# Bidirectional scan mixer with gated pooling and a routed expert layer

A Trainium2 kernel in raw Bass, and a series of changes to it. Each change is traced through the code, then its result is given.

The kernel projects 256 tokens into conv, gate, pooling and scan inputs, mixes them with a bidirectional grouped scan and a pooled branch, and then sends the tokens through a routed set of 32 experts taken two at a time. The sync engine streams weights through a ring of SBUF slots and later through expert slots. The tensor engine accumulates into eight PSUM banks, which the scalar and vector engines evacuate, while the GPSIMD engine does window sums and other work. Every cross-engine order is an explicit semaphore count, for example `pair_ready` for finished projections and `pair_act` or `pair_dve` for evacuated ones. The expert loop `pair` runs 16 times through `all_pairs`, and each trip computes gate, up and down products for its gathered tokens and scatters the result into the sums in `banks[0]` to `banks[3]`.

## The inputs

The reference program's inputs, by name, type and shape:

~~~text
x: float32 [1, 256, 1024]
c: float32 [1, 1024]
w_ada: float32 [1, 1024, 6144]
b_ada: float32 [1, 6144]
w_in: float32 [1, 1024, 9280]
conv_w: float32 [1, 5, 4096]
conv_b: float32 [1, 4096]
a_log_f: float32 [1, 32]
a_log_b: float32 [1, 32]
dt_bias_f: float32 [1, 32]
dt_bias_b: float32 [1, 32]
d_skip: float32 [1, 32]
ssd_norm_g: float32 [1, 2048]
w_ssd_out: float32 [1, 2048, 1024]
pool_w: float32 [1, 4, 256, 256]
pool_scale: float32 [1, 1024]
w_pool_out: float32 [1, 1024, 1024]
gate_b: float32 [1, 2048]
w_o: float32 [1, 1024, 1024]
ln1_g: float32 [1, 1024]
ln1_b: float32 [1, 1024]
router_wg: float32 [1, 1024, 4]
router_bg: float32 [1, 4]
router_we: float32 [1, 1024, 32]
router_be: float32 [1, 32]
exp_w_gate: float32 [1, 32, 1024, 512]
exp_w_up: float32 [1, 32, 1024, 512]
exp_w_down: float32 [1, 32, 512, 1024]
ln2_g: float32 [1, 1024]
ln2_b: float32 [1, 1024]
~~~

## The kernel

This version passes the check below. Parts that the changes do not touch are left out, as marked.

~~~python
from contextlib import ExitStack
import numpy as np
import concourse.bass as bass
from concourse import mybir
F32 = mybir.dt.float32
I32 = mybir.dt.int32
F32R = mybir.dt.float32r
ALU = mybir.AluOpType
ACT = mybir.ActivationFunctionType
AX = mybir.AxisListType
P = 128
T = 256
TT = T // P
D = 1024
KD = D // P
DI = 2 * D
NX = DI // P
GROUPS = 8
HPG = 4
HEADS = GROUPS * HPG
HD = 64
TAPS = 5
PAD = TAPS // 2
CH = 128
NC = T // CH
WINDOWS = (2, 4, 8, 16)
WMAX = max(WINDOWS) // 2
EG, EPG = 4, 8
NE = EG * EPG
HID = 512
KH = HID // P
C = 64
NPAIR = NE // 2
PASSES = T // C
ALPHA = 2.0 ** 0.25
EPS = 1e-5
CW = 512
BIG = 1.0e30
# ... lines 39 to 43 left out
CONST_COLS = dict(ident=P, tri_f=P, tri_b=P, strict=P, ones=P, every32=P, slot=PASSES * C, rev4=EG, rev8=EPG,
                  edge=len(WINDOWS) * 2 * WMAX)
PARAM_COLS = dict(conv_w=32 * TAPS, conv_b=32, norm_g=NX, pool_scale=KD, gate_b=2 * KD, b_ada=6 * KD, d_skip=NX,
                  c=KD, dt_bias=1, a_log=1)
def columns(widths):
    at, out = 0, {}
    for name, w in widths.items():
        out[name] = (at, at + w)
        at += w
    return out, at
CONST_AT, CONST_W = columns(CONST_COLS)
PARAM_AT, PARAM_W = columns(PARAM_COLS)
def build(nc, t_in, consts_d, params_d, router_b, out_d):
# ... lines 57 to 60 left out
    cs_d = nc.dram_tensor("cs_scratch", (2 * HEADS, T), F32, kind="Internal").ap()
    with ExitStack() as ctx:
        arena_start = -(-nc.sbuf_base // 32) * 32
        arena = ctx.enter_context(nc.sbuf_tensor("arena", [P, 53200], F32))
        banks = [ctx.enter_context(nc.psum_tensor(f"bank{i}", [P, 512], F32)) for i in range(8)]
        def sem(name):
            return ctx.enter_context(nc.semaphore(name))
        KB = 256
        def at(kb, *dims, parts=P):
            start, n = int(kb * KB), int(np.prod(dims))
            view = arena[0:parts, start:start + n]
            if len(dims) == 1:
                return view
            names = "abcd"[:len(dims)]
            return view.rearrange(f"p ({' '.join(names)}) -> p {' '.join(names)}", **dict(zip(names, dims)))
        def rounded(name, kb, *dims):
            whole = nc.alloc_sbuf_tensor_at(name, [P, *dims], F32R, offset=arena_start + int(kb * 1024))
            return whole[(slice(None),) * (len(dims) + 1)]
# ... lines 79 to 84 left out
        BT = at(64, GROUPS, T)
        CT = at(72, GROUPS, T)
# ... lines 87 to 96 left out
        UW = T + 2 * WMAX
# ... lines 98 to 105 left out
        CPAD = CH // 2
# ... lines 107 to 146 left out
        def const(name):
            a, b = CONST_AT[name]
            return consts[:, a:b]
        def param(name):
            a, b = PARAM_AT[name]
            return params[:, a:b]
# ... lines 153 to 156 left out
        PAIR_OF = {"B": 0, "C": 4, "x": 8, "z": 16, "u": 24, "g": 28}
        N_CONV = 16
        POOL_ORDER = (3, 2, 1, 0)
# ... lines 160 to 173 left out
            sem("scan_in"), sem("scan_done"), sem("dec_done"), sem("rows_done"), sem("cols_psum"), sem("cols_done"))
        pair_ready, pair_act, pair_dve = sem("pair_ready"), sem("pair_act"), sem("pair_dve")
        conv_steps, conv_silu = sem("conv_steps"), sem("conv_silu")
        b_copied, steps_ready = sem("b_copied"), sem("steps_ready")
        ssd_a, tok_copied, cb_masked, cexp_ready, exp_ready = (sem("ssd_a"), sem("tok_copied"), sem("cb_masked"),
                                                               sem("cexp_ready"), sem("exp_ready"))
        x_scaled, c_scaled, scores_ready, states_psum, states_sb, y_psum, y_out = (
            sem("x_scaled"), sem("c_scaled"), sem("scores_ready"), sem("states_psum"), sem("states_sb"),
            sem("y_psum"), sem("y_out"))
        pool_sums, pool_diff, gates_ready, z_silu, yg_ready, sq_ready = (
            sem("pool_sums"), sem("pool_diff"), sem("gates_ready"), sem("z_silu"), sem("yg_ready"), sem("sq_ready"))
        gvar_psum, gvar_sb, grstd_ready, grstd_psum, yn_ready, mix_ready = (
            sem("gvar_psum"), sem("gvar_sb"), sem("grstd_ready"), sem("grstd_psum"), sem("yn_ready"),
            sem("mix_ready"))
        xh2_ready, h2_psum, h2_act, h2_dve, lg_psum, ln_gb_used = (
            sem("xh2_ready"), sem("h2_psum"), sem("h2_act"), sem("h2_dve"), sem("lg_psum"), sem("ln_gb_used"))
        rt_dve, rt_act, mask_ready, rank_psum, rank_ready = (
            sem("rt_dve"), sem("rt_act"), sem("mask_ready"), sem("rank_psum"), sem("rank_ready"))
        sel_weighted, sel_ready, gather_half, xe_ready, gate_psum, up_psum, hs_ready, hm_ready = (
            sem("sel_weighted"), sem("sel_ready"), sem("gather_half"), sem("xe_ready"), sem("gate_psum"),
            sem("up_psum"), sem("hs_ready"), sem("hm_ready"))
        selT_psum, selT_sb, hT_psum, hT_sb, yd_psum, y0_sb, y1_sb, scattered = (
            sem("selT_psum"), sem("selT_sb"), sem("hT_psum"), sem("hT_sb"), sem("yd_psum"), sem("y0_sb"),
            sem("y1_sb"), sem("scattered"))
        so_full, wo_full = [sem(f"so_full{i}") for i in range(2)], [sem(f"wo_full{i}") for i in range(2)]
        conv_first = sem("conv_first")
        split_ready, h_split = sem("split_ready"), sem("h_split")
        w_hi_ready, h_hi_ready = sem("w_hi_ready"), sem("h_hi_ready")
        out_ready, alpha_ident_ready, x1_used = (sem("out_ready"), sem("alpha_ident_ready"), sem("x1_used"))
        passes_ready, more_full, more_free, more_sel, more_gathered, more_xe = (
            sem("passes_ready"), sem("more_full"), sem("more_free"), sem("more_sel"), sem("more_gathered"),
            sem("more_xe"))
        more_gate_up, more_hs, more_hm, more_turned, more_turned_sb, more_down, more_ysb = (
            sem("more_gate_up"), sem("more_hs"), sem("more_hm"), sem("more_turned"), sem("more_turned_sb"),
            sem("more_down"), sem("more_ysb"))
        pool_chain, act_chain, dve_chain = sem("pool_chain"), sem("act_chain"), sem("dve_chain")
        loads = []
        def cols_of(w, c0, n=2 * P):
            return w[:, c0:c0 + n].rearrange("(k p) n -> p k n", p=P)
        def add_ada(j):
            for i in (2 * j, 2 * j + 1):
                loads.append(("ada", i, cols_of(w_ada, 256 * i), (ada_partial, i + 1)))
# ... lines 216 to 218 left out
        for kind, base, n in (("B", B0, 4), ("C", C0, 4), ("x", XBC0, 8), ("z", Z0, 8), ("u", U0, 4), ("g", G0, 8)):
            for i in range(n):
                splits.append(len(loads))
                loads.append((kind, i, cols_of(w_in, base + 256 * i), (pair_ready, PAIR_OF[kind] + i + 1)))
                if kind in "xz" and i % 2:
                    add_ada(4 + i // 2 + (4 if kind == "z" else 0))
        loads.append(("pool_w", 0, t_in["pool_w"][0].rearrange("g (k p) n -> p (g k) n", p=P), (pair_ready, POUT0)))
        for j in range(4):
            loads.append(("pool_out", j, cols_of(t_in["w_pool_out"][0], 256 * j), (pair_ready, POUT0 + j + 1)))
        index_of = {(k, i): n for n, (k, i, _, _) in enumerate(loads)}
        slot_of = [n % 5 if n <= index_of["g", 0] else n % 3 for n in range(len(loads))]
        turn = [slot_of[:n + 1].count(slot_of[n]) for n in range(len(loads))]
        before = [max((m for m in range(n) if slot_of[m] == slot_of[n]), default=None) for n in range(len(loads))]
        def ring_slot(n):
            return at(ring_kb[slot_of[n]], KD, 2 * P)
        def wait_loaded(eng, n):
            eng.wait_ge(ring_full[slot_of[n]], 16 * turn[n])
        def loaded(eng, key):
            wait_loaded(eng, index_of[key])
            return ring_slot(index_of[key])
        def ssd_out_slot(j):
            return at(so_kb[j % 2], NX, 2 * P)
        def w_o_slot(hf):
            return at(wo_kb[hf], KD, CW)
        def chain(eng, s):
            n = [0]
            def link(ins):
                n[0] += 1
                ins.then_inc(s, 1)
                eng.wait_ge(s, n[0])
            return link
        def moe_src(e, m):
            w = (w_gate, w_up, w_down)[m // 2]
            return w[bass.ds(e + m % 2, 1)].rearrange("o (k p) n -> p (o k) n", p=P)
        def moe_slot(n):
            return at(moe_kb[n % 8], *((KD, CW) if n % 6 < 4 else (KH, D)))
        def moe_loaded(eng, it, q0, m):
            n = 6 * q0 + m
            eng.wait_ge(moe_full[n % 8], 48 * it + 16 * (n // 8 + 1))
            return moe_slot(n)
        def moe_used(eng, it, n):
            q0, kind = n // 6, (n % 6) // 2
            if kind == 0:
                eng.wait_ge(gate_psum, 4 * it + q0 + 1)
            elif kind == 1:
                eng.wait_ge(up_psum, 4 * it + q0 + 1)
            else:
                eng.wait_ge(yd_psum, 8 * it + 2 * q0 + 2)
        def all_pairs(eng, body):
            body(0, 0)
            body(0, 1)
            with eng.Fori(0, 3) as it:
                for u in range(4):
                    body(it, 2 + u)
            body(0, 14)
            body(0, 15)
        N_STEPS = 2 * (TAPS - 1)
        def tile_of(p):
            return NX + 2 * p if p < PAIR_OF["x"] else 2 * (p - PAIR_OF["x"])
        def conv_dst(p):
            if p < 4:
                return BT[:, 2 * p:2 * p + 2, :]
            if p < 8:
                return CT[:, 2 * (p - 4):2 * (p - 4) + 2, :]
            return xT[:, 2 * (p - 8):2 * (p - 8) + 2, :]
        def further_passes(eng, step):
            eng.wait_ge(passes_ready, 1)
            passes = eng.value_load(passes_i[0:1, 0:1], min_val=1, max_val=PASSES)
            with eng.If(passes > 1):
                with eng.Fori(1, passes) as b:
                    with eng.Fori(0, NPAIR) as q:
                        step(b, q, NPAIR * (b - 1) + q)
        block = ctx.enter_context(nc.Block())
        @block.sync
        def _(sp):
            def moe_load(it, n):
                e = 8 * it + 2 * (n // 6)
                sp.dma_start(moe_slot(n), moe_src(e, n % 6)).then_inc(moe_full[n % 8], 16)
            sp.dma_start(params, params_d).then_inc(in_params, 16)
            sp.dma_start(consts, consts_d).then_inc(in_consts, 16)
            for n, (kind, i, src, _) in enumerate(loads):
                if n == 2:
                    sp.dma_start(xtmp, x_tok_d).then_inc(in_x, 16)
                if before[n] is not None:
                    sp.wait_ge(*loads[before[n]][3])
                sp.dma_start(ring_slot(n), src).then_inc(ring_full[slot_of[n]], 16)
                if kind == "pool_out" and i == 1:
                    sp.wait_ge(y_psum, GROUPS)
                    sp.wait_ge(pair_ready, MIX0)
                    for j in range(2):
                        moe_load(0, j)
            def ssd_out_load(j):
                w = t_in["w_ssd_out"][0]
                sp.dma_start(ssd_out_slot(j), cols_of(w, 256 * j)).then_inc(so_full[j % 2], 16)
            ssd_out_load(0)
            sp.wait_ge(gvar_psum, 1)
            moe_load(0, 2)
            sp.wait_ge(pair_ready, SOUT0)
            ssd_out_load(1)
            for hf in range(2):
                sp.dma_start(w_o_slot(hf), cols_of(t_in["w_o"][0], hf * CW, CW)).then_inc(wo_full[hf], 16)
            for j in (2, 3):
                sp.wait_ge(pair_ready, SOUT0 + j - 1)
                ssd_out_load(j)
            sp.wait_ge(pair_ready, SOUT0 + 3)
            for n in (3, 4):
                moe_load(0, n)
            sp.wait_ge(pair_ready, WO0)
            moe_load(0, 5)
            sp.wait_ge(pair_ready, N_PAIRS)
            for n in range(6, 8):
                moe_load(0, n)
# ... lines 331 to 337 left out
            def reload(b, q, n):
                sp.wait_ge(more_free, n + 1)
                for m in range(6):
                    sp.dma_start(moe_slot(m), moe_src(2 * q, m)).then_inc(more_full, 16)
            further_passes(sp, reload)
            for t in range(TT):
                for n in range(2):
                    cs = slice(n * 512, (n + 1) * 512)
                    sp.wait_ge(out_ready, 2 * t + n + 1)
                    sp.dma_start(out_tok_d[:, t, cs], x1[:, t, cs]).then_inc(out_stored, 16)
            sp.wait_ge(out_stored, 32 * TT)
        @block.gpsimd
        def _(pool):
# ... lines 351 to 369 left out
            def load_decay(g):
                for d in range(2):
                    h0 = d * HEADS + g * HPG
                    pool.dma_start(decay[g % 3][:, d], cs_d[h0:h0 + HPG, :].unsqueeze(0).to_broadcast([P, HPG, T]))\
                        .then_inc(in_decay[g % 3], 16)
            holds = [None] * len(psum_buf)
            n_sums = [0]
            def window_sums(o):
                w = POOL_ORDER[o]
                for i in range(2):
                    if o or i:
                        pool.wait_ge(pool_sums, 2 * o + i)
                    lo, hi = 1, UW
                    for s in range(w + 1):
                        n = n_sums[0] % 3
                        n_sums[0] += 1
                        if holds[n] is not None:
                            pool.wait_ge(pool_diff, holds[n] + 1)
                            holds[n] = None
                        if s == 0:
# ... lines 390 to 399 left out
                        else:
                            ins.then_inc(pool_sums, 1)
                            holds[n] = 2 * o + i
            load_decay(0)
# ... lines 404 to 406 left out
            for g in range(GROUPS):
# ... lines 408 to 432 left out
                if g == 5:
                    pool.wait_ge(pair_act, PAIR_OF["g"])
                    pool.wait_ge(ada_full, 12)
                if g >= 5:
# ... lines 437 to 449 left out
        def _(act):
# ... lines 451 to 458 left out
            def sqrt_of(n):
                act.wait_ge(var_ready, n + 1)
                act.activation(stat[:, 24 + n:25 + n], stat[:, 16 + n:17 + n], ACT.Sqrt).then_inc(rstd_ready, 1)
# ... lines 462 to 474 left out
            def leading(m):
                if m < len(splits):
                    n = splits[m]
                    wait_loaded(act, n)
                    if m >= 2:
                        act.wait_ge(*loads[splits[m - 2]][3])
                    act.activation(w_hi[m % 2], ring_slot(n), ACT.Copy).then_inc(w_hi_ready, 1)
            leading(0)
# ... lines 483 to 491 left out
            act.activation(row[4], row[3], ACT.Ln).then_inc(dt_act, 1)
            def copy_pair(p, dst):
                act.wait_ge(pair_ready, p + 1)
                act.activation(dst, banks[p % 3][:, :].rearrange("p (a t) -> p a t", a=2), ACT.Copy)\
                   .then_inc(pair_act, 1)
            def silu_pair(p):
                act.wait_ge(conv_steps, N_STEPS * (p + 1))
                act.activation(conv_dst(p), conv_dst(p), ACT.Silu).then_inc(conv_silu, 1)
            act.wait_ge(zeros_done, 1)
            for p in range(N_CONV):
# ... lines 502 to 504 left out
                leading(p + 2)
                act.wait_ge(pair_act, p + 1)
                for i in range(2):
                    m, a = tile_of(p) + i, PARAM_AT["conv_b"][0] + tile_of(p) + i
                    last = act.activation(conv_dst(p)[:, i, :], stage[p % 3][:, i, 0:T], ACT.Identity,
                                          scale=conv_w[:, m, 0:1], bias=params[:, a:a + 1])
                last.then_inc(conv_first, 1)
                if p == 6:
                    act.wait_ge(scan_done, 1)
                    act.activation(row[5][0:HEADS, 0:CH], row[6][0:HEADS, 0:CH], ACT.Exp, scale=-1.0,
                                   bias=row[6][0:HEADS, CH - 1:CH])
                    act.activation(row[5][HEADS:2 * HEADS, 0:CH], row[6][HEADS:2 * HEADS, CH:T], ACT.Exp, scale=-1.0,
                                   bias=row[6][HEADS:2 * HEADS, CH:CH + 1]).then_inc(dec_done, 1)
                if p >= 1:
                    silu_pair(p - 1)
# ... lines 520 to 531 left out
            def carried_exps(g):
                act.wait_ge(in_decay[g % 3], 32 * (g // 3 + 1))
                if g >= 2:
                    act.wait_ge(y_psum, g - 1)
                act.activation(cexp[g % 2][:, 0], decay[g % 3][:, 0, :, CH:T], ACT.Exp)
                act.activation(cexp[g % 2][:, 1], decay[g % 3][:, 1, :, 0:CH], ACT.Exp).then_inc(cexp_ready, 1)
            def inner_exps(g):
                act.wait_ge(steps_ready, g + 1)
                e = decay[g % 3][:, :, :, :]
                act.activation(e, e, ACT.Exp).then_inc(exp_ready, 1)
            def group_states(g):
                act.wait_ge(states_psum, g + 1)
                if g >= 2:
                    act.wait_ge(y_psum, g - 1)
                act.activation(st[g % 2], banks[5][:, :].rearrange("p (d n) -> p d n", d=2),
                               ACT.Copy).then_inc(states_sb, 1)
            def silu_z(i):
                act.wait_ge(pair_act, PAIR_OF["z"] + 2 * i + 2)
                act.activation(zT[:, 4 * i:4 * i + 4, :], zT[:, 4 * i:4 * i + 4, :], ACT.Silu).then_inc(z_silu, 1)
            def square_y(i):
                act.wait_ge(yg_ready, i + 1)
                act.activation(xT[:, 4 * i:4 * i + 4, :], zT[:, 4 * i:4 * i + 4, :], ACT.Square).then_inc(sq_ready, 1)
            for j in range(10):
                for p in (16 + 2 * j, 17 + 2 * j):
                    if p < PAIR_OF["u"]:
                        t0 = 2 * (p - PAIR_OF["z"])
                        copy_pair(p, zT[:, t0:t0 + 2, :])
                    elif p < PAIR_OF["g"]:
                        t0 = 2 * (p - PAIR_OF["u"])
                        copy_pair(p, uT[:, t0:t0 + 2, WMAX:WMAX + T])
                    else:
                        t0 = 2 * (p - PAIR_OF["g"])
                        copy_pair(p, gT[:, t0:t0 + 2, :])
                    leading(p + 2)
                    if p % 2 == 0 and 1 <= j <= GROUPS:
                        inner_exps(j - 1)
                if j < GROUPS:
                    group_copies(j)
                if 1 <= j <= GROUPS:
                    group_states(j - 1)
                if j < GROUPS:
                    carried_exps(j)
                if 3 <= j <= 6:
                    silu_z(j - 3)
                if 6 <= j <= 8:
                    square_y(j - 6)
            square_y(3)
            act.wait_ge(pair_act, MIX0)
            for k in range(2 * KD):
                a = PARAM_AT["gate_b"][0] + k
                last = act.activation(gT[:, k, :], gT[:, k, :], ACT.Sigmoid, bias=params[:, a:a + 1])
            last.then_inc(gates_ready, 1)
            for o, w in enumerate(POOL_ORDER):
                p = MIX0 + o
                act.wait_ge(pair_ready, p + 1)
                for i in range(2):
                    k = 2 * w + i
                    a = PARAM_AT["pool_scale"][0] + k
                    last = act.activation(uT[:, k, 0:T], banks[p % 3][:, i * T:(i + 1) * T], ACT.Identity,
                                          scale=params[:, a:a + 1])
                last.then_inc(pair_act, 1)
            act.wait_ge(gvar_sb, 1)
            act.activation(rs, vtmp, ACT.Sqrt).then_inc(grstd_ready, 1)
            act.wait_ge(y_out, GROUPS)
            act.dma_start(ln_g, t_in["ln1_g"].to_broadcast([P, D])).then_inc(in_ln, 16)
            act.dma_start(ln_b, t_in["ln1_b"].to_broadcast([P, D])).then_inc(in_ln, 16)
            act.wait_ge(pair_ready, SOUT0)
            act.dma_start(x1, x_tok_d).then_inc(in_resid, 16)
            act.wait_ge(grstd_psum, 1)
# ... lines 601 to 618 left out
            def gathered(it, q0):
                for half in range(2):
                    act.wait_ge(gather_half, 8 * it + 2 * q0 + half + 1)
                    for i in range(4):
                        k = 4 * half + i
                        last = act.activation(xe[q0 % 2][:, k, :], banks[4 + half][:, i * P:(i + 1) * P], ACT.Identity,
                                              scale=sc2p[:, k:k + 1], bias=modc[:, 3 * KD + k:3 * KD + k + 1])
                    last.then_inc(xe_ready, 1)
            def pair(it, q0):
                act.wait_ge(gate_psum, 4 * it + q0 + 1)
                if q0:
                    act.wait_ge(hm_ready, 4 * it + q0)
                act.activation(hs, banks[6][:, :], ACT.Silu).then_inc(hs_ready, 1)
                if q0 != NPAIR - 1:
                    gathered(it, q0 + 1)
# ... lines 634 to 648 left out
        def _(pe):
# ... lines 650 to 659 left out
            def ada_whole(j):
                pe.wait_ge(ada_sb_ready, j + 1)
                if j // 2 in (2, 5):
                    last = pe.matmul(banks[7][:, :], every32, ada_sb, start=True, stop=True)
                else:
                    for i in range(4):
                        last = pe.transpose(banks[7][:, i * P:(i + 1) * P], ada_sb[:, i * P:(i + 1) * P], ident)
                last.then_inc(ada_full, 1)
# ... lines 668 to 690 left out
            def bank_of(p):
                if p >= 3:
                    if p - 3 < POUT0:
                        pe.wait_ge(pair_act, p - 2)
                    else:
                        pe.wait_ge(pair_dve, p - 2 - POUT0)
                return banks[p % 3]
            def project(p, w, k_tiles, src):
                bank = bank_of(p)
                for i in range(2):
                    c0 = i * P
                    for k in range(k_tiles):
                        last = pe.matmul(bank[:, i * T:(i + 1) * T], w[:, k, c0:c0 + P], src(k), start=(k == 0),
                                         stop=(k == k_tiles - 1))
                last.then_inc(pair_ready, 1)
            def project_split(p):
                pe.wait_ge(split_ready, p + 1)
                lo, hi = w_lo[slot_of[splits[p]]], w_hi[p % 2]
                bank = bank_of(p)
                for i in range(2):
                    cs = slice(i * P, (i + 1) * P)
                    for k in range(KD):
                        for n, (a, b) in enumerate(((lo, h_hi), (hi, h_lo), (hi, h_hi))):
                            last = pe.matmul(bank[:, i * T:(i + 1) * T], a[:, k, cs], b[:, k, :],
                                             start=(k == 0 and n == 0), stop=(k == KD - 1 and n == 2))
                last.then_inc(pair_ready, 1)
            def group_a(g):
                pe.wait_ge(conv_silu, PAIR_OF["x"] + g + 1)
# ... lines 719 to 791 left out
            for o, g in enumerate(POOL_ORDER):
                pe.wait_ge(pool_diff, 2 * o + 2)
                project(MIX0 + o, w[:, 2 * g:2 * g + 2, :], 2, lambda k: uT[:, 2 * g + k, WMAX:WMAX + T])
            pe.wait_ge(sq_ready, 4)
            for hh in range(2):
                for i in range(2):
# ... lines 798 to 800 left out
            last.then_inc(gvar_psum, 1)
            pe.wait_ge(pair_act, POUT0)
            for j in range(4):
                w = loaded(pe, ("pool_out", j))
                if j == 3:
                    pe.wait_ge(grstd_ready, 1)
                    for hh in range(2):
                        for q in range(4):
                            last = pe.matmul(banks[(5, 6, 7, 3)[q]][:, hh * T:(hh + 1) * T],
                                             every32[32 * q:32 * q + 32, :], rs[32 * q:32 * q + 32, hh, :],
                                             start=True, stop=True)
                    last.then_inc(grstd_psum, 1)
                project(POUT0 + j, w, KD, lambda k: uT[:, k, 0:T])
            pe.wait_ge(yn_ready, 1)
            for j in range(4):
                pe.wait_ge(so_full[j % 2], 16 * (j // 2 + 1))
                project(SOUT0 + j, ssd_out_slot(j), NX, lambda k: zT[:, k, :])
            pe.wait_ge(mix_ready, 4)
            for t in range(TT):
                for hf in range(2):
                    pe.wait_ge(wo_full[hf], 16)
                    w = w_o_slot(hf)
                    bank = bank_of(WO0 + 2 * t + hf)
                    for k in range(KD):
                        last = pe.matmul(bank[:, :], gT[:, k, t * P:(t + 1) * P], w[:, k, :], start=(k == 0),
                                         stop=(k == KD - 1))
                    last.then_inc(pair_ready, 1)
            def router(t):
                pe.wait_ge(xh2_ready, t + 1)
# ... lines 830 to 842 left out
            def start_sums(t):
                for n in range(2):
                    last = pe.matmul(banks[2 * t + n][:, :], alpha_ident, x1[:, t, n * 512:(n + 1) * 512], start=True,
                                     stop=False, skip_group_check=True)
                last.then_inc(x1_used, 1)
# ... lines 848 to 850 left out
            start_sums(0)
            router(1)
            start_sums(1)
            pe.wait_ge(mask_ready, 1)
            pe.matmul(banks[5][:, 0:NE], strict, msk[:, 0, :], start=True, stop=True)
            pe.matmul(banks[5][:, NE:2 * NE], ones, msk[:, 0, :], start=True, stop=False)
            pe.matmul(banks[5][:, NE:2 * NE], strict, msk[:, 1, :], start=False, stop=True)
            pe.matmul(banks[5][:, 2 * NE:3 * NE], ones, msk[:, 0, :], start=True, stop=False)
            pe.matmul(banks[5][:, 2 * NE:3 * NE], ones, msk[:, 1, :], start=False, stop=True).then_inc(rank_psum, 1)
            def gather(it, q0):
                pe.wait_ge(sel_ready, 4 * it + q0 + 1)
                for half in range(2):
                    for i in range(4):
                        k = 4 * half + i
                        for t in range(TT):
                            last = pe.matmul(banks[4 + half][:, i * P:(i + 1) * P], xh2[:, t, k * P:(k + 1) * P],
                                             sel[q0 % 2][:, t, :], start=(t == 0), stop=(t == TT - 1))
                    last.then_inc(gather_half, 1)
            gather(0, 0)
            def pair(it, q0):
                q, b = 4 * it + q0, q0 % 2
                pe.wait_ge(xe_ready, 8 * it + 2 * q0 + 2)
                if q0:
                    pe.wait_ge(y0_sb, q)
                for m, bank, done in ((0, banks[6], gate_psum), (2, banks[7], up_psum)):
                    if m == 2 and q0:
                        pe.wait_ge(y1_sb, q)
                    w = [moe_loaded(pe, it, q0, m + e) for e in range(2)]
                    for k in range(KD):
                        for e in range(2):
                            last = pe.matmul(bank[e * C:(e + 1) * C, :], xe[b][:, k, e * C:(e + 1) * C], w[e][:, k, :],
                                             start=(k == 0), stop=(k == KD - 1))
                    last.then_inc(done, 1)
                if q0 != NPAIR - 1:
                    if q0:
                        pe.wait_ge(hT_sb, q)
                        pe.wait_ge(selT_sb, q)
                    gather(it, q0 + 1)
                    pe.wait_ge(xe_ready, 8 * it + 2 * q0 + 4)
                pe.wait_ge(sel_weighted, q + 1)
                for t in range(TT):
                    last = pe.transpose(banks[5][:, t * P:(t + 1) * P], selw[b][:, t, :], ident)
                last.then_inc(selT_psum, 1)
                pe.wait_ge(hm_ready, q + 1)
                for k in range(KH):
                    last = pe.transpose(banks[4][:, k * P:(k + 1) * P], hm[:, k * P:(k + 1) * P], ident)
                last.then_inc(hT_psum, 1)
                pe.wait_ge(hT_sb, q + 1)
                w = [moe_loaded(pe, it, q0, 4 + e) for e in range(2)]
                for n in range(2):
                    for k in range(KH):
                        for e in range(2):
                            last = pe.matmul(banks[6 + n][e * C:(e + 1) * C, :], hTs[:, k, e * C:(e + 1) * C],
                                             w[e][:, k, n * CW:(n + 1) * CW], start=(k == 0), stop=(k == KH - 1))
                    last.then_inc(yd_psum, 1)
                pe.wait_ge(selT_sb, q + 1)
                for n in range(2):
                    pe.wait_ge((y0_sb, y1_sb)[n], q + 1)
                    for t in range(TT):
                        last = pe.matmul(banks[2 * t + n][:, :], selT[b][:, t * P:(t + 1) * P], ysb[b][:, n, :],
                                         start=False, stop=(q0 == NPAIR - 1), skip_group_check=True)
                last.then_inc(scattered, 1)
            all_pairs(pe, pair)
            def further(b, q, n):
                pe.wait_ge(more_sel, 2 * n + 2)
# ... lines 916 to 948 left out
                last.then_inc(more_free, 1)
            pe.wait_ge(scattered, NPAIR)
            pe.transpose(banks[4][:, 0:P], ident, ident).then_inc(more_free, 1)
            further_passes(pe, further)
        @block.vector
        def _(dve):
            link = chain(dve, dve_chain)
            def norm_stats(halves, n):
                bn = stat[:, 32:44].rearrange("p (a b) -> p a b", a=2)
                for i in range(2):
                    last = dve.bn_stats(bn[:, i, :], halves[i])
                link(last)
                link(dve.bn_aggr(stat[:, 2 * n:2 * n + 2], stat[:, 32:44]))
                link(dve.tensor_scalar(stat[:, 50:51], stat[:, 2 * n + 1:2 * n + 2], EPS, None, ALU.add))
                dve.reciprocal(stat[:, 16 + n:17 + n], stat[:, 50:51]).then_inc(var_ready, 1)
            def normalise(dst, src, n):
                dve.wait_ge(rstd_ready, n + 1)
                return dve.tensor_scalar(dst, src, stat[:, 2 * n:2 * n + 1], stat[:, 24 + n:25 + n], ALU.subtract,
                                         ALU.mult)
            def centre_scale(dst, src, gain, n):
                return dve.scalar_tensor_tensor(out=dst, in0=src, scalar=stat[:, 2 * n:2 * n + 1], in1=gain,
                                                op0=ALU.subtract, op1=ALU.mult)
            def scale_shift(dst, shift, n):
                dve.wait_ge(rstd_ready, n + 1)
                return dve.scalar_tensor_tensor(out=dst, in0=dst, scalar=stat[:, 24 + n:25 + n], in1=shift,
                                                op0=ALU.mult, op1=ALU.add)
            dve.wait_ge(silu_c_ready, 1)
            dve.tensor_copy(c32, silu_c.unsqueeze(2).to_broadcast([P, KD, 32])).then_inc(c32_ready, 1)
            def ada_copy(j):
                dve.wait_ge(ada_partial, 2 * j + 2)
                if j:
                    dve.wait_ge(ada_full, j)
                dve.tensor_copy(ada_sb, banks[7][:, :]).then_inc(ada_sb_ready, 1)
            def ada_finish(j):
# ... lines 983 to 991 left out
                a = PARAM_AT["b_ada"][0] + 4 * j
                dve.tensor_tensor(dst, dst, params[:, a:a + 4], ALU.add).then_inc(ada_done, 1)
            for j in range(4):
                if j == 0:
# ... lines 996 to 1016 left out
            def split(m):
                if m < len(splits):
                    n = splits[m]
                    dve.wait_ge(w_hi_ready, m + 1)
                    dve.tensor_tensor(w_lo[slot_of[n]], ring_slot(n), w_hi[m % 2].bitcast(F32), ALU.subtract)\
                       .then_inc(split_ready, 1)
# ... lines 1023 to 1042 left out
            def conv(p):
                dve.wait_ge(conv_first, p + 1)
                m0, n0 = tile_of(p), N_STEPS * p
                for k in range(1, TAPS):
# ... lines 1047 to 1089 left out
            def group_scores(g):
                dve.wait_ge(exp_ready, g + 1)
                dve.wait_ge(cb_masked, g + 1)
                for d in range(2):
                    e = decay[g % 3][:, d]
                    last = dve.tensor_tensor(e, e, cbm[:, d].rearrange("p c l -> p (c l)").unsqueeze(1).to_broadcast(
                        [P, HPG, T]), ALU.mult)
                last.then_inc(scores_ready, 1)
            def group_out(g):
                dve.wait_ge(y_psum, g + 1)
                for i in range(2):
                    k = 2 * g + i
                    a = PARAM_AT["d_skip"][0] + k
                    last = dve.scalar_tensor_tensor(out=xT[:, k, :], in0=xT[:, k, :], scalar=params[:, a:a + 1],
                                                    in1=banks[3][:, i * T:(i + 1) * T], op0=ALU.mult, op1=ALU.add)
                last.then_inc(y_out, 1)
            def pool_mean(o):
                w = POOL_ORDER[o]
                for i in range(2):
                    n = 2 * w + i
                    dve.wait_ge(pool_sums, 2 * o + i + 1)
                    buf = (sum(2 * (v + 1) for v in POOL_ORDER[:o]) + (i + 1) * (w + 1) - 1) % 3
                    s = psum_buf[buf][:, WMAX:WMAX + T]
# ... lines 1113 to 1116 left out
                    dve.scalar_tensor_tensor(out=u, in0=s, scalar=1.0 / WINDOWS[w], in1=u, op0=ALU.mult,
                                             op1=ALU.subtract).then_inc(pool_diff, 1)
            def gate_y(i):
                dve.wait_ge(y_out, 2 * i + 2)
                dve.wait_ge(z_silu, i + 1)
                dve.tensor_tensor(zT[:, 4 * i:4 * i + 4, :], xT[:, 4 * i:4 * i + 4, :], zT[:, 4 * i:4 * i + 4, :],
                                  ALU.mult).then_inc(yg_ready, 1)
            for j in range(10):
                if j <= 4:
# ... lines 1126 to 1137 left out
                if j >= 6:
                    pool_mean(j - 6)
                if j >= 2:
                    group_out(j - 2)
                if j < GROUPS:
                    group_steps(j)
                if 5 <= j <= 7:
                    gate_y(j - 5)
            gate_y(3)
            dve.wait_ge(gates_ready, 1)
            def gate_pool(j):
                p = POUT0 + j
                dve.wait_ge(pair_ready, p + 1)
                g = gT[:, KD + 2 * j:KD + 2 * j + 2, :]
                dve.tensor_tensor(g, banks[p % 3][:, :].rearrange("p (a t) -> p a t", a=2), g,
                                  ALU.mult).then_inc(pair_dve, 1)
            dve.wait_ge(gvar_psum, 1)
            link(dve.tensor_scalar(vtmp, banks[4][:, :].rearrange("p (a t) -> p a t", a=2), 1.0 / 256, EPS, ALU.mult,
                                   ALU.add))
# ... lines 1157 to 1168 left out
            for j in range(4):
                p = SOUT0 + j
                dve.wait_ge(pair_ready, p + 1)
                g = gT[:, 2 * j:2 * j + 2, :]
                dve.tensor_tensor(g, banks[p % 3][:, :].rearrange("p (a t) -> p a t", a=2), g,
                                  ALU.mult).then_inc(pair_dve, 1)
                dve.wait_ge(pair_dve, p - POUT0 + 1)
                dve.tensor_tensor(g, g, gT[:, KD + 2 * j:KD + 2 * j + 2, :], ALU.add).then_inc(mix_ready, 1)
            dve.tensor_scalar(alpha_ident, ident, ALPHA, None, ALU.mult).then_inc(alpha_ident_ready, 1)
            dve.wait_ge(in_ln, 32)
            dve.wait_ge(in_resid, 16)
            for t in range(TT):
                for hf in range(2):
                    p, cs = WO0 + 2 * t + hf, slice(hf * 512, (hf + 1) * 512)
                    dve.wait_ge(pair_ready, p + 1)
                    dve.tensor_tensor(tmp_row[:, cs], banks[p % 3][:, :], grow[:, 0, cs], ALU.mult)\
                       .then_inc(pair_dve, 1)
# ... lines 1186 to 1196 left out
                norm_stats([x1[:, t, 0:512], x1[:, t, 512:D]], 3 + 2 * t)
                normalise(xh2[:, t, :], x1[:, t, :], 3 + 2 * t).then_inc(xh2_ready, 1)
                dve.wait_ge(h2_psum, 2 * t + 2)
                for k in range(4, 8):
# ... lines 1201 to 1204 left out
            def small(a, n, *dims):
                v = r_t[:, a:a + TT * n]
                return v.rearrange("p (t n) -> p t n", t=TT) if not dims else \
                    v.rearrange("p (t g e) -> p t g e", t=TT, g=dims[0])
            def over(v, n):
                return v.to_broadcast([P, TT, n])
# ... lines 1211 to 1221 left out
            def first_max(onehot, values, maximum, tie, tie_max, rev, n):
                link(dve.tensor_tensor(tie, values, over(maximum, n), ALU.is_equal))
                link(dve.tensor_tensor(tie, tie, rev.unsqueeze(1).to_broadcast([P, TT, n]), ALU.mult))
                link(dve.tensor_reduce(tie_max, tie, AX.X, ALU.max))
                link(dve.tensor_tensor(onehot, tie, over(tie_max, n), ALU.is_equal))
# ... lines 1227 to 1272 left out
            def select(it, q0):
                if q0 >= 2:
                    dve.wait_ge(gather_half, 8 * it + 2 * q0 - 2)
                    dve.wait_ge(sel_weighted, 4 * it + q0 - 1)
                dve.tensor_tensor(sel[q0 % 2].rearrange("p t (e j) -> p t e j", e=2),
# ... lines 1278 to 1281 left out
            select(0, 0)
            select(0, 1)
            def pair(it, q0):
                q, b = 4 * it + q0, q0 % 2
                dve.wait_ge(up_psum, q + 1)
                dve.wait_ge(hs_ready, q + 1)
                if q0:
                    dve.wait_ge(hT_psum, q)
                dve.tensor_tensor(hm, banks[7][:, :], hs, ALU.mult).then_inc(hm_ready, 1)
                dve.wait_ge(selT_psum, q + 1)
                if q0 >= 2:
                    dve.wait_ge(scattered, q - 1)
                dve.tensor_copy(selT[b], banks[5][:, 0:T]).then_inc(selT_sb, 1)
                dve.wait_ge(hT_psum, q + 1)
                if q0:
                    dve.wait_ge(yd_psum, 2 * q)
                dve.tensor_copy(hTs, banks[4][:, :].rearrange("p (k n) -> p k n", k=KH)).then_inc(hT_sb, 1)
                for n, done in enumerate((y0_sb, y1_sb)):
                    dve.wait_ge(yd_psum, 2 * q + n + 1)
                    dve.tensor_tensor(ysb[b][:, n, :], banks[6 + n][:, :], grow[:, 1, n * 512:(n + 1) * 512],
                                      ALU.mult).then_inc(done, 1)
                if q0 < NPAIR - 2:
                    select(it, q0 + 2)
            all_pairs(dve, pair)
            dve.wait_ge(scattered, NPAIR)
            def further(b, q, n):
                dve.wait_ge(more_free, n + 1)
# ... lines 1309 to 1317 left out
                dve.wait_ge(more_hs, n + 1)
                dve.tensor_tensor(hm, banks[7][:, :], hs, ALU.mult).then_inc(more_hm, 1)
                dve.wait_ge(more_turned, n + 1)
                dve.tensor_copy(selT[0], banks[5][:, 0:T])
                dve.tensor_copy(hTs, banks[4][:, :].rearrange("p (k n) -> p k n", k=KH)).then_inc(more_turned_sb, 1)
                dve.wait_ge(more_down, n + 1)
                for half in range(2):
# ... lines 1325 to 1358 left out
    def cols(v):
        return v.reshape(-1, P).T
    def rows(f, b):
        out = np.zeros((P, 1), np.float32)
        out[0:HEADS, 0], out[HEADS:2 * HEADS, 0] = f, b
        return out
# ... lines 1365 to 1372 left out
STREAMED = ["x", "w_ada", "b_ada", "w_in", "pool_w", "w_pool_out", "w_ssd_out", "w_o", "ln1_g", "ln1_b", "router_wg",
            "router_we", "exp_w_gate", "exp_w_up", "exp_w_down", "ln2_g", "ln2_b"]
def kernel(**inputs):
# ... lines 1376 to 1383 left out
    t = {k: nc.dram_tensor(f"in_{k}", a.shape, F32, kind="ExternalInput").ap() for k, a in arrays.items()}
    out = nc.dram_tensor("out", inp["x"].shape, F32, kind="ExternalOutput").ap()
# ... lines 1386 to 1389 left out
~~~

## The check

Each version is built for the chip and then run in the instruction-level simulator with its race detector on. The run must end, and the outputs must be finite and agree with the reference within bounds. A version can fail by a data race (a PSUM bank conflict among them), a semaphore race, a deadlock, NaN or inf, wrong values, a read of memory that it has not written, or a refusal by the build. The simulator fills memory that was never written with NaN and refuses most reads of bytes that still belong to an earlier tile.

## Change 1, to the kernel above

~~~diff
--- before.py
+++ after.py
@@ -1144,7 +1144,7 @@
                 if 5 <= j <= 7:
                     gate_y(j - 5)
             gate_y(3)
-            dve.wait_ge(gates_ready, 1)
+            dve.wait_ge(pair_act, MIX0)
             def gate_pool(j):
                 p = POUT0 + j
                 dve.wait_ge(pair_ready, p + 1)
~~~

The change makes the vector engine wait for `pair_act` at `MIX0` instead of `gates_ready` before `gate_pool`. Two things are to be checked: whether the `pair_ready` wait in `gate_pool` orders the Sigmoid writes to the upper half of `gT` before its reads, and whether the loop over `SOUT0 + j` reads the lower half of `gT` only after its Sigmoid writes.

The Sigmoid loop writes all 16 rows of `gT` and stands on the scalar engine before the pool loop, whose four trips each end in `last.then_inc(pair_act, 1)`. Pairs 0 to 35 bring `pair_act` to `MIX0`, 36, and the pool trips bring it to `POUT0`, 40. The tensor engine passes `pe.wait_ge(pair_act, POUT0)` before any `project(POUT0 + j, ...)`, and `gate_pool` awaits the `pair_ready` count of that projection. The Trainium skill's PSUM page calls the ScalarE queue strict FIFO, and eight pool activations follow the last Sigmoid before the count is 40. The new wait at 36 counts copies only, yet the `pair_ready` wait puts rows 8 to 15 behind their Sigmoids.

The loop over `SOUT0 + j` waits for `pair_ready` at `p + 1` before it reads rows `2 * j` and `2 * j + 1`. The tensor engine issues `project(SOUT0 + j, ...)` after all four `POUT0` projections, so it has passed the same `pair_act` wait at 40. Rows 0 to 7 are therefore also finished when they are read.

Verdict: it passes the check.

Result: the version passed the check.

## Change 2, to the kernel above

~~~diff
--- before.py
+++ after.py
@@ -576,11 +576,6 @@
                 if 6 <= j <= 8:
                     square_y(j - 6)
             square_y(3)
-            act.wait_ge(pair_act, MIX0)
-            for k in range(2 * KD):
-                a = PARAM_AT["gate_b"][0] + k
-                last = act.activation(gT[:, k, :], gT[:, k, :], ACT.Sigmoid, bias=params[:, a:a + 1])
-            last.then_inc(gates_ready, 1)
             for o, w in enumerate(POOL_ORDER):
                 p = MIX0 + o
                 act.wait_ge(pair_ready, p + 1)
~~~

The change removes the scalar engine's in-place Sigmoid over `gT`, with the `pair_act` wait before it and the `gates_ready` increment after it. Two things are to be checked: whether the vector engine's `dve.wait_ge(gates_ready, 1)` has an increment that satisfies it, and whether `gT` holds the sigmoid of the projection plus `gate_b` when `gate_pool` and the mixing loop multiply by it.

The vector engine executes `dve.wait_ge(gates_ready, 1)` after `gate_y(3)`. The increment that this wait counted on was `last.then_inc(gates_ready, 1)`, which the diff deletes with its block. The count stays at 0 against a wait for 1, so the vector engine parks there.

Behind that wait stands the vector engine's write of `vtmp`. The scalar engine finishes the pool loop, which needs only earlier work, and stops at `act.wait_ge(gvar_sb, 1)` ahead of its Sqrt of `vtmp`, so `grstd_ready` stays at 0. The tensor engine projects `POUT0` to `POUT0 + 2` and at `j == 3` stops at `pe.wait_ge(grstd_ready, 1)`. `pair_ready` is then 43, and the sync engine waits at `sp.wait_ge(pair_ready, SOUT0)` for 44. All four are parked in one chain that ends at a semaphore with no increment to come.

There is a second fault at `gT`: it keeps the bare projection, without `gate_b` and Sigmoid. `gate_pool` and the mixing loop stand behind the stuck wait, so those values are never read and the deadlock comes first.

Verdict: it deadlocks.

Result: the version deadlocked.

~~~text
DeadlockException: Deadlock detected!
simulate(): machine quiescent with 43 timeline(s) still parked — deadlock:
  core 0 I-1112: parked on SemWait { wait: SyncWait { sync_type: semaphore, id: 175, ant_name: Some("gvar_sb"), wait_mode: sem_ge_imm, wait_value: Some(1), wait_reg: None }, receive_overhead_ns: 8 }
  core 0 I-1114: parked on DeviceAcquire { device: Engine { engine: Activation, component: WAIT_STAGE }, role: OTHER, parts: DeviceParts { mask: 65535, mode: 0 } }
  core 0 I-197: parked on SemWait { wait: SyncWait { sync_type: semaphore, id: 149, ant_name: Some("pair_ready"), wait_mode: sem_ge_imm, wait_value: Some(44), wait_reg: None }, receive_overhead_ns: 0 }
  core 0 I-3897: parked on DeviceAcquire { device: Engine { engine: PE, component: WAIT_STAGE }, role: OTHER, parts: DeviceParts { mask: 65535, mode: 0 } }
[cut]
~~~

## Change 3, on top of change 1

This one passes the check and is taken as given; later changes start from it.

~~~diff
--- before.py
+++ after.py
@@ -226,7 +226,8 @@
         for j in range(4):
             loads.append(("pool_out", j, cols_of(t_in["w_pool_out"][0], 256 * j), (pair_ready, POUT0 + j + 1)))
         index_of = {(k, i): n for n, (k, i, _, _) in enumerate(loads)}
-        slot_of = [n % 5 if n <= index_of["g", 0] else n % 3 for n in range(len(loads))]
+        first = index_of["g", 1]
+        slot_of = [(n - first) % (5 if n < first else 3) for n in range(len(loads))]
         turn = [slot_of[:n + 1].count(slot_of[n]) for n in range(len(loads))]
         before = [max((m for m in range(n) if slot_of[m] == slot_of[n]), default=None) for n in range(len(loads))]
         def ring_slot(n):
@@ -561,7 +562,12 @@
                         copy_pair(p, uT[:, t0:t0 + 2, WMAX:WMAX + T])
                     else:
                         t0 = 2 * (p - PAIR_OF["g"])
-                        copy_pair(p, gT[:, t0:t0 + 2, :])
+                        act.wait_ge(pair_ready, p + 1)
+                        for i in range(2):
+                            a = PARAM_AT["gate_b"][0] + t0 + i
+                            last = act.activation(gT[:, t0 + i, :], banks[p % 3][:, i * T:(i + 1) * T], ACT.Sigmoid,
+                                                  bias=params[:, a:a + 1])
+                        last.then_inc(pair_act, 1)
                     leading(p + 2)
                     if p % 2 == 0 and 1 <= j <= GROUPS:
                         inner_exps(j - 1)
@@ -576,11 +582,6 @@
                 if 6 <= j <= 8:
                     square_y(j - 6)
             square_y(3)
-            act.wait_ge(pair_act, MIX0)
-            for k in range(2 * KD):
-                a = PARAM_AT["gate_b"][0] + k
-                last = act.activation(gT[:, k, :], gT[:, k, :], ACT.Sigmoid, bias=params[:, a:a + 1])
-            last.then_inc(gates_ready, 1)
             for o, w in enumerate(POOL_ORDER):
                 p = MIX0 + o
                 act.wait_ge(pair_ready, p + 1)
@@ -857,16 +858,18 @@
             pe.matmul(banks[5][:, NE:2 * NE], strict, msk[:, 1, :], start=False, stop=True)
             pe.matmul(banks[5][:, 2 * NE:3 * NE], ones, msk[:, 0, :], start=True, stop=False)
             pe.matmul(banks[5][:, 2 * NE:3 * NE], ones, msk[:, 1, :], start=False, stop=True).then_inc(rank_psum, 1)
-            def gather(it, q0):
+            def gather(it, q0, half):
                 pe.wait_ge(sel_ready, 4 * it + q0 + 1)
-                for half in range(2):
-                    for i in range(4):
-                        k = 4 * half + i
-                        for t in range(TT):
-                            last = pe.matmul(banks[4 + half][:, i * P:(i + 1) * P], xh2[:, t, k * P:(k + 1) * P],
-                                             sel[q0 % 2][:, t, :], start=(t == 0), stop=(t == TT - 1))
-                    last.then_inc(gather_half, 1)
-            gather(0, 0)
+                if q0:
+                    pe.wait_ge(xe_ready, 8 * it + 2 * q0 + half - 1)
+                for i in range(4):
+                    k = 4 * half + i
+                    for t in range(TT):
+                        last = pe.matmul(banks[4 + half][:, i * P:(i + 1) * P], xh2[:, t, k * P:(k + 1) * P],
+                                         sel[q0 % 2][:, t, :], start=(t == 0), stop=(t == TT - 1))
+                last.then_inc(gather_half, 1)
+            for half in range(2):
+                gather(0, 0, half)
             def pair(it, q0):
                 q, b = 4 * it + q0, q0 % 2
                 pe.wait_ge(xe_ready, 8 * it + 2 * q0 + 2)
@@ -882,20 +885,19 @@
                                              start=(k == 0), stop=(k == KD - 1))
                     last.then_inc(done, 1)
                 if q0 != NPAIR - 1:
-                    if q0:
-                        pe.wait_ge(hT_sb, q)
-                        pe.wait_ge(selT_sb, q)
-                    gather(it, q0 + 1)
-                    pe.wait_ge(xe_ready, 8 * it + 2 * q0 + 4)
+                    gather(it, q0 + 1, 0)
+                pe.wait_ge(hm_ready, q + 1)
+                for k in range(KH):
+                    last = pe.transpose(banks[7][:, k * P:(k + 1) * P], hm[:, k * P:(k + 1) * P], ident)
+                last.then_inc(hT_psum, 1)
                 pe.wait_ge(sel_weighted, q + 1)
                 for t in range(TT):
-                    last = pe.transpose(banks[5][:, t * P:(t + 1) * P], selw[b][:, t, :], ident)
+                    last = pe.transpose(banks[6][:, t * P:(t + 1) * P], selw[b][:, t, :], ident)
                 last.then_inc(selT_psum, 1)
-                pe.wait_ge(hm_ready, q + 1)
-                for k in range(KH):
-                    last = pe.transpose(banks[4][:, k * P:(k + 1) * P], hm[:, k * P:(k + 1) * P], ident)
-                last.then_inc(hT_psum, 1)
+                if q0 != NPAIR - 1:
+                    gather(it, q0 + 1, 1)
                 pe.wait_ge(hT_sb, q + 1)
+                pe.wait_ge(selT_sb, q + 1)
                 w = [moe_loaded(pe, it, q0, 4 + e) for e in range(2)]
                 for n in range(2):
                     for k in range(KH):
@@ -903,7 +905,6 @@
                             last = pe.matmul(banks[6 + n][e * C:(e + 1) * C, :], hTs[:, k, e * C:(e + 1) * C],
                                              w[e][:, k, n * CW:(n + 1) * CW], start=(k == 0), stop=(k == KH - 1))
                     last.then_inc(yd_psum, 1)
-                pe.wait_ge(selT_sb, q + 1)
                 for n in range(2):
                     pe.wait_ge((y0_sb, y1_sb)[n], q + 1)
                     for t in range(TT):
@@ -1288,14 +1289,14 @@
                 if q0:
                     dve.wait_ge(hT_psum, q)
                 dve.tensor_tensor(hm, banks[7][:, :], hs, ALU.mult).then_inc(hm_ready, 1)
+                dve.wait_ge(hT_psum, q + 1)
+                if q0:
+                    dve.wait_ge(yd_psum, 2 * q)
+                dve.tensor_copy(hTs, banks[7][:, :].rearrange("p (k n) -> p k n", k=KH)).then_inc(hT_sb, 1)
                 dve.wait_ge(selT_psum, q + 1)
                 if q0 >= 2:
                     dve.wait_ge(scattered, q - 1)
-                dve.tensor_copy(selT[b], banks[5][:, 0:T]).then_inc(selT_sb, 1)
-                dve.wait_ge(hT_psum, q + 1)
-                if q0:
-                    dve.wait_ge(yd_psum, 2 * q)
-                dve.tensor_copy(hTs, banks[4][:, :].rearrange("p (k n) -> p k n", k=KH)).then_inc(hT_sb, 1)
+                dve.tensor_copy(selT[b], banks[6][:, 0:T]).then_inc(selT_sb, 1)
                 for n, done in enumerate((y0_sb, y1_sb)):
                     dve.wait_ge(yd_psum, 2 * q + n + 1)
                     dve.tensor_tensor(ysb[b][:, n, :], banks[6 + n][:, :], grow[:, 1, n * 512:(n + 1) * 512],
~~~

## Change 4, on top of change 3

~~~diff
--- before.py
+++ after.py
@@ -180,8 +180,8 @@
         x_scaled, c_scaled, scores_ready, states_psum, states_sb, y_psum, y_out = (
             sem("x_scaled"), sem("c_scaled"), sem("scores_ready"), sem("states_psum"), sem("states_sb"),
             sem("y_psum"), sem("y_out"))
-        pool_sums, pool_diff, gates_ready, z_silu, yg_ready, sq_ready = (
-            sem("pool_sums"), sem("pool_diff"), sem("gates_ready"), sem("z_silu"), sem("yg_ready"), sem("sq_ready"))
+        pool_sums, pool_diff, z_silu, yg_ready, sq_ready = (
+            sem("pool_sums"), sem("pool_diff"), sem("z_silu"), sem("yg_ready"), sem("sq_ready"))
         gvar_psum, gvar_sb, grstd_ready, grstd_psum, yn_ready, mix_ready = (
             sem("gvar_psum"), sem("gvar_sb"), sem("grstd_ready"), sem("grstd_psum"), sem("yn_ready"),
             sem("mix_ready"))
@@ -562,12 +562,7 @@
                         copy_pair(p, uT[:, t0:t0 + 2, WMAX:WMAX + T])
                     else:
                         t0 = 2 * (p - PAIR_OF["g"])
-                        act.wait_ge(pair_ready, p + 1)
-                        for i in range(2):
-                            a = PARAM_AT["gate_b"][0] + t0 + i
-                            last = act.activation(gT[:, t0 + i, :], banks[p % 3][:, i * T:(i + 1) * T], ACT.Sigmoid,
-                                                  bias=params[:, a:a + 1])
-                        last.then_inc(pair_act, 1)
+                        copy_pair(p, gT[:, t0:t0 + 2, :])
                     leading(p + 2)
                     if p % 2 == 0 and 1 <= j <= GROUPS:
                         inner_exps(j - 1)
~~~

The change deletes the `gates_ready` semaphore and evacuates the `g` pairs into `gT` with `copy_pair` in place of the Sigmoid with the `gate_b` bias. Two things are to be checked: whether `gT` holds the sigmoid of the projection plus `gate_b` when `gate_pool` and the mixing loop read it, and whether no remaining wait or increment names `gates_ready`.

In the version it starts from, the scalar engine adds `gate_b` and applies `ACT.Sigmoid` while it evacuates each `g` pair, and the separate in-place loop over `gT` after `square_y(3)` is already gone. The diff turns that evacuation into `copy_pair(p, gT[:, t0:t0 + 2, :])`, whose activation is `ACT.Copy` with no bias. All 16 rows of `gT` then hold the bare projection. `gate_pool` multiplies `banks[p % 3]` by rows 8 to 15, and the loop over `SOUT0 + j` multiplies by rows 0 to 7, as they stand. A gate should lie between 0 and 1. With zero bias, a projection of -4 now scales its branch by -4 instead of 0.018, and one of 4 scales by 4 instead of 0.982.

The vector engine there waits with `dve.wait_ge(pair_act, MIX0)`, and the block with the `gates_ready` increment has left, so deleting the name strands neither a wait nor an increment among the lines shown. `copy_pair` still raises `pair_act` once per pair, so the waits on that count are met. The run therefore proceeds on finite but wrong gates and delivers wrong values.

Verdict: it gives wrong values.

Result: the version gave wrong values.

~~~text
output 0 (1, 256, 1024): relative error 8.384e-01 (under 2e-2 is asked for); farthest at (0, 195, 940): -3.3374063968658447 for 7.154034614562988
~~~
